# A change to a kernel

A Trainium2 kernel in Tile. Each change is traced through the code before it is run; then its result is given, and at the end why.

## The inputs

From the reference program:

~~~python
D_MODEL = 1024
BATCH = 1
SEQ = 256
DEPTH = 2
N_A = DEPTH // 2
N_B = DEPTH - N_A
HEAD_DIM = 64
CHUNK = 128
N_SG = 12
SG_WIDTH = N_SG * HEAD_DIM
DIL_PAIRS = ((128, 1), (512, 4), (2048, 16))
HEADS_PER_DIL = 4
N_DIL_HEADS = HEADS_PER_DIL * len(DIL_PAIRS)
DIL_Q_WIDTH = N_DIL_HEADS * HEAD_DIM
DIL_OUT_WIDTH = HEADS_PER_DIL * HEAD_DIM
N_MEM = 256
MEM_HEADS = 4
MEM_WIDTH = MEM_HEADS * HEAD_DIM
N_EXPERTS = 16
N_EXPERT_GROUPS = 4
EXPERTS_PER_GROUP = N_EXPERTS // N_EXPERT_GROUPS
TOP_K = 2
D_EXPERT = 1024
MOE_BLOCK = 128
ALPHA = (2 * DEPTH) ** 0.25
BETA = (8 * DEPTH) ** -0.25
LN_EPS = 1e-5
ATT_SCALE = 1.0 / math.sqrt(HEAD_DIM)
RET_HEADS = 8
RET_DK = 64
RET_DV = 128
RET_CHUNK = 128
RET_THETA = 10000.0
DSA_HEADS = 8
DSA_DIM = 64
ROT_DIM = DSA_DIM // 4
ROPE_THETA = 500000.0
IDX_HEADS = 4
IDX_DIM = 64
TOPK_MAX = 256
Q_BLOCK = 128
RWKV_HEADS = 8
RWKV_DIM = 64
DECAY_LORA = 64
AAA_LORA = 64
GATE_LORA = 128
RWKV_GN_EPS = 64e-5
D_FF = 2816
RMS_EPS = 1e-6
def setup_inputs(seed=0):
    out = dict(first_inputs(seed))
    for name, value in second_inputs(seed + 1).items():
        if name != "x":
            out[name + "_2"] = value
    return out
def setup_inputs(seed=0):
    import zlib
    import numpy as np
    out = dict(_drawn_inputs(seed))
    spreads = {}
    factors = {'sg_ln_g': 7.659,
     'sg_ln_b': 3.231,
     'norm_ffa_2': 2.7,
     'rwkv_w2_2': 8.0,
     'rwkv_a0_2': 2.848,
     'rwkv_k_k_2': 26.378,
     'rwkv_k_a_2': 5.21,
     'rwkv_ln_w_2': 16.819,
     'rwkv_ln_b_2': 23.986,
     'norm_ffb_2': 4.198,
     'norm_final_2': 22.842}
    for name, (base, spread) in spreads.items():
        noise = np.random.default_rng([zlib.crc32(name.encode()), seed]).standard_normal(out[name].shape)
        drawn = base * np.exp(spread * noise) if base else spread * noise
        out[name] = __import__('jax').numpy.asarray(drawn.astype(out[name].dtype))
    for name, factor in factors.items():
        out[name] = (out[name] * factor).astype(out[name].dtype)
    return out
~~~

## The kernel

This version passes the check below. Parts that the changes do not touch are left out, as marked.

~~~python
import math
from contextlib import ExitStack
import numpy as np
import concourse.bacc as bacc
import concourse.bass as bass
import concourse.tile as tile
from concourse import mybir
from concourse.bass_utils import run_bass_kernel_spmd
F32 = mybir.dt.float32
F32R = mybir.dt.float32r
BF = mybir.dt.bfloat16
I32 = mybir.dt.int32
# ... lines 13 to 42 left out
    same = (p[:, None, None] // 32 == c4[None, :, None])
# ... lines 44 to 66 left out
    o = 0
    for k, v in parts.items():
        off[k] = (o, v.shape[1])
        o += v.shape[1]
    table = np.ascontiguousarray(np.concatenate([v for v in parts.values()], 1).astype(f))
    lg = np.log(f(1.0) - f(2.0) ** (f(-5.0) - np.arange(8, dtype=f))).astype(f)
    rel = (np.arange(256)[None, :] - p[:, None]).astype(f)
    dec = np.where(rel[:, None, :] >= 0, np.exp(lg[None, :, None] * np.maximum(rel, 0)[:, None, :]), 0.0)
    dec = (dec * 0.125).astype(f).reshape(128, 2048)
    return table, off, np.ascontiguousarray(np.concatenate([dec, einit], 1))
class Env:
    pass
def mm3(nc, out, L, R, first, last, skip=False):
    (lh, ll), (rh, rl) = L, R
    seq = ((lh, rh), (lh, rl), (ll, rh))
    for i, (a, b) in enumerate(seq):
        m = nc.tensor.matmul(out, a, b, start=first and i == 0, stop=last and i == 2, skip_group_check=skip)
    return m
def bc(ap, axis, n):
    shape = list(ap.shape)
    idx = [slice(None)] * axis + [None] + [slice(None)] * (len(shape) - axis)
    shape.insert(axis, n)
    return ap[tuple(idx)].to_broadcast(shape)
def setup(ctx, tc, I, off):
    e = Env()
    e.tc, e.nc, e.I, e.off = tc, tc.nc, I, off
    nc = tc.nc
    P = lambda n, b, **k: ctx.enter_context(tc.tile_pool(name=n, bufs=b, **k))
    e.pool = P
    e.k = P("consts", 1)
    ident = e.k.tile([128, 128], F32, name="ident")
    nc.gpsimd.dma_start(ident, I["cst"][:, :128])
    e.c = {"ident": ident}
    e.ones = e.k.tile([128, 128], F32, name="ones")
    nc.vector.memset(e.ones, 1.0)
    e.eps = P("edge", 1, side="right").tile([128, 56], F32, name="eps")[:, :4]
    for i, v in enumerate((1e-6, 64e-5, 1e-5, -0.5 * E05)):
        nc.vector.memset(e.eps[:, i:i + 1], v)
    e.ahead, e.chain = 20000, 8000
    e.tail, e.first = (), None
    return e
def setup2(ctx, e):
    P = lambda n, b: ctx.enter_context(e.tc.tile_pool(name=n, bufs=b, reuse_waits="tile"))
    e.per = P("per", 1)
    e.w2 = [P("mw", 3), P("mwhl", 3), P("mwlo", 2)]
    ncol = e.I["cst"].shape[1] - 128
    e.cst = e.per.tile([128, ncol], F32, name="cst")
    e.c.update({k: e.cst[:, o - 128:o - 128 + w] for k, (o, w) in e.off.items() if k != "ident"})
    e.vec = e.per.tile([128, L2, NVEC], F32, name="vec")
    with e.tc.high_priority(offset=2 * e.ahead):
        e.nc.scalar.dma_start(e.vec, e.I["vecs"])
    e.half = e.per.tile([128, L2, 16], F32, name="half")
    e.less = e.per.tile([128, L2, 18], F32, name="less")
    e.gf = e.per.tile([128, D], F32, name="gf")
def constants2(e):
    e.nc.sync.dma_start(e.cst, e.I["cst"][:, 128:])
    e.nc.sync.dma_start(e.gf, bcast_row(e.I["norm_final_2"], D))
    with behind(e, e.begun):
        o = VOFF["w0"]
        e.nc.vector.tensor_scalar(e.half, e.vec[:, :, o:o + 16], 0.5, None, op0=OP.mult)
        m, k = VOFF["mu"], VOFF["k_a"] - VOFF["w0"]
        for q, x in ((e.less[:, :, 0:14], e.vec[:, :, m:m + 14]), (e.less[:, :, 14:18], e.half[:, :, k:k + 4])):
            e.nc.vector.tensor_scalar(q, x, -1.0, 1.0, op0=OP.mult, op1=OP.add)
def open_x(e, stack=None):
    e.xs = stack or ExitStack()
    p = e.xs.enter_context(e.tc.tile_pool(name="x2", bufs=1, side="right", reuse_waits="tile"))
    e.xT = p.tile([128, KD, T], F32, name="xT")
def scopes(e, kind):
    e.stack = ExitStack()
    P = lambda n, b: e.stack.enter_context(e.tc.tile_pool(name=n, bufs=b, reuse_waits="tile"))
    if kind == "ffn":
        banks(e, bank=4, sbank=2, ubank=2)
        e.rings = [e.w2, [P("fw", 3), P("fwhl", 2), P("fwlo", 3)]]
        e.act = P("fact", 2)
        e.s1 = P("fs1", 6)
        e.s2 = P("fs2", 4)
        e.s4 = P("fs4", 2)
    elif kind == "mix":
        banks(e, bank=3, abank=3, sbank=2)
        e.rings = [e.w2]
# ... lines 147 to 153 stand in the diff
    e.b4 = lambda: e.pb4.tile([128, 1024], F32, name="b4", tag="b4")
    e.y4 = lambda: e.pb4.tile([128, 4, T], F32R, name="y4", tag="b4")
    e.u1 = lambda: e.pu1.tile([128, 256], F32, name="u1")
    e.u2 = lambda: e.pu2.tile([128, 512], F32, name="u2")
    e.t4 = lambda: e.s4.tile([128, 1024], F32, name="t4")
def banks(e, **n):
    for nm, k in n.items():
        p = e.stack.enter_context(e.tc.tile_pool(name="ps" + nm, bufs=k, space=PSUM, reuse_waits="tile"))
        setattr(e, nm, lambda p=p, nm=nm: p.tile([128, 512], F32, name=nm))
def vcol(e, l, name, i):
    o = VOFF[name] + i
    return e.vec[:, l, o:o + 1]
def hcol(e, l, name, i):
    o = VOFF[name] - VOFF["w0"] + i
    return e.half[:, l, o:o + 1]
def ccol(e, l, name, i):
    o = {"mu": 0, "k_a": 14}[name] + i
    return e.less[:, l, o:o + 1]
def chunk(e, src, after=(), moving=False):
    nc = e.nc
    a = src.shape[1]
    out = []
    with e.tc.high_priority(offset=e.ahead):
        for i in range(2):
            pw, ph, pl = e.rings[i % len(e.rings)]
            w = pw.tile([128, 1024], F32, name="w")
            d = nc.sync.dma_start(w.rearrange("p (a b) -> p a b", a=a // 2), src[:, i * (a // 2):(i + 1) * (a // 2)])
            hi, lo = [turned(q, 1024, n, 32 if moving else 0) for q, n in ((ph, "whi"), (pl, "wlo"))]
            c = nc.scalar.copy(hi, w)
            with behind(e, after):
                m = nc.vector.tensor_sub(lo, w, hi.bitcast(F32))
            e.tail = (d, c, m)
            h3, l3 = [q.rearrange("p (a b) -> p a b", a=a // 2) for q in (hi, lo)]
            out += [(h3[:, k], l3[:, k]) for k in range(a // 2)]
    return out
def behind(e, tail):
    st = ExitStack()
    for i in tail:
        st.enter_context(e.tc.issue_after(i.ins))
    return st
def cols(e, wv, c0, n=256, moving=False):
    return chunk(e, wv[:, :, c0:c0 + n], (), moving)
def col(q, k):
    return q[k] if isinstance(q, list) else q[:, k]
def proj_T(e, u, h, c0=0, bank=None):
    pb = (bank or e.sbank)().rearrange("p (j t) -> p j t", j=2)
    n = len(u)
    for k in range(n):
        for j in range(2):
            mm3(e.nc, pb[:, j], [q[:, c0 + j * 128:c0 + (j + 1) * 128] for q in u[k]], [col(q, k) for q in h],
                k == 0 and j == 0, k == n - 1, skip=True)
    return pb
def proj_N(e, u, h):
    pb = e.sbank().rearrange("p (t f) -> p t f", t=2)
    n = len(u)
    for k in range(n):
        for t in range(2):
            mm3(e.nc, pb[:, t], [col(q, k)[:, t * 128:(t + 1) * 128] for q in h], u[k],
                k == 0 and t == 0, k == n - 1, skip=True)
    return pb
def rms_row(e, cols=False, bank=None):
    nc = e.nc
    s1 = e.t1()
    part = [e.t1(), e.t1()]
    for i in range(2):
        sq = e.t4()
        nc.scalar.activation(sq.rearrange("p (k t) -> p k t", k=4), e.xT[:, 4 * i:4 * i + 4], AF.Square)
        nc.vector.tensor_reduce(part[i], sq.rearrange("p (k t) -> p t k", k=4), axis=AX.X, op=OP.add)
    nc.vector.tensor_add(s1, part[0], part[1])
    pb = (bank or e.bank)()
    nc.tensor.matmul(pb[:, :T], e.ones, s1, start=True, stop=True)
    rs = e.t1()
    nc.scalar.activation(rs, pb[:, :T], AF.Sqrt, bias=e.eps[:, 0:1], scale=1.0 / D)
    nc.vector.reciprocal(rs, rs)
    if not cols:
        return rs
    pc = e.bank()
    for t in range(2):
        nc.tensor.transpose(pc[:, t * 128:(t + 1) * 128], rs[:, t * 128:(t + 1) * 128], e.c["ident"])
    rc = e.act.tile([128, 2], F32, name="rc2")
# ... lines 234 to 261 left out
def ffn(e, l, name, wi, wo):
# ... lines 263 to 266 left out
    acc = [e.bank() for _ in range(4)]
# ... lines 268 to 323 left out
def ret_stream(e, l, h, rc, g):
    nc, I = e.nc, e.I
# ... lines 326 to 332 left out
    Y = e.b4().rearrange("p (t f) -> p t f", t=2)
# ... lines 334 to 339 left out
def retention(e, l, g, src, yh, yl):
    nc, I = e.nc, e.I
    ident = e.c["ident"]
    qk, V, Y = src
    Y = Y.rearrange("p t (h v) -> p t h v", h=4)
# ... lines 345 to 348 left out
    kp = [e.u2().rearrange("p (a t) -> p a t", a=2) for _ in range(2)]
# ... lines 350 to 393 left out
    for c in range(2):
        for j in range(2):
            cur = (c, j, scores(c, j))
            if prev:
                values(*prev)
            prev = cur
# ... lines 400 to 410 left out
def dsa_stream(e, l, h, rc):
    nc, I = e.nc, e.I
    wv = I["w_in_2"][l].rearrange("(k p) f -> p k f", p=128)
    nat = [e.b4() for _ in range(2)]
# ... lines 415 to 426 left out
def dsa(e, l, src, yh, yl):
    nc, I = e.nc, e.I
# ... lines 429 to 431 left out
    qT = [e.u2().rearrange("p (a t) -> p a t", a=2) for _ in range(2)]
# ... lines 433 to 467 left out
    def select(t):
# ... lines 469 to 486 left out
        for _ in range(8):
# ... lines 488 to 507 left out
    def attend(t, a, lg):
# ... lines 509 to 519 left out
        for j in range(2):
            for kt in range(t + 1):
                nc.tensor.matmul(po[j * 64:(j + 1) * 64, a], V[:, kt], pT[:, kt, j], start=kt == 0, stop=kt == t,
                                 tile_position=(0, 64 * j))
# ... lines 524 to 529 left out
    for t in range(2):
        for a in range(4):
            cur = (t, a, probs(t, a))
            if prev:
                attend(*prev)
            prev = cur
# ... lines 536 to 540 left out
def rwkv_stream(e, l, h, rs, begun):
    nc, I = e.nc, e.I
    big = [e.t4().rearrange("p (a t) -> p a t", a=4) for _ in range(3)]
    lo = e.t2().rearrange("p (a t) -> p a t", a=2)
    sub = {}
    for n, c in enumerate(RW):
# ... lines 547 to 558 left out
def rwkv_front(e, l, sub):
    nc, I = e.nc, e.I
    ident = e.c["ident"]
    wz = e.t4()
# ... lines 563 to 572 left out
    Gs = [e.gs.tile([128, 512], F32, name="gs").rearrange("p (t k f) -> p t k f", t=2, k=2) for _ in range(4)]
# ... lines 574 to 577 left out
    for P in range(4):
# ... lines 579 to 610 left out
        nc.vector.scalar_tensor_tensor(kk, k, vcol(e, l, "k_k", P), pn[:, :256], op0=OP.mult, op1=OP.mult)
        kh = e.t1()
        nc.vector.tensor_scalar(kh, a, 1.0, hcol(e, l, "k_a", P), op0=OP.subtract, op1=OP.mult)
        nc.vector.scalar_tensor_tensor(kh, kh, 1.0, k, op0=OP.add, op1=OP.mult)
        rkp = e.t1()
        nc.vector.scalar_tensor_tensor(rkp, r, vcol(e, l, "r_k", P), kh, op0=OP.mult, op1=OP.mult)
        nc.tensor.matmul(pn[:, 256:], e.c["bones"], rkp, start=True, stop=True)
        bv = e.k1()
        nc.vector.tensor_mul(bv, pn[:, 256:], v)
        RT = e.k1()
        nc.vector.tensor_mul(c8(RT), c8(r), W[:, :, 1:33])
        bt, kt, bh, kh2 = a, kh, e.t1(), rkp
        nc.vector.scalar_tensor_tensor(bt, a, 1.0, kk, op0=OP.add, op1=OP.mult)
        nc.vector.scalar_tensor_tensor(c8(bt), c8(bt), 0.5, Wi, op0=OP.mult, op1=OP.mult)
        AT = kk
        nc.vector.scalar_tensor_tensor(c8(AT), c8(kk), -1.0, W[:, :, 0:32], op0=OP.mult, op1=OP.mult)
        nc.vector.tensor_mul(c8(kt), c8(kh), Wi)
        wc = W[:, :, 32:33].to_broadcast([128, 8, 32])
        nc.vector.tensor_mul(c8(bh), c8(bt), wc)
        nc.vector.tensor_mul(c8(kh2), c8(kt), wc)
        return RT, bv, WC, (AT, bt, kt, bh, kh2)
    def within(P, RT, bv, WC, ops):
        AT, bt, kt, bh, kh2 = ops
        ar = e.t4().rearrange("p (c h a t) -> p c h a t", c=8, h=2, a=2)
        nc.gpsimd.memset(ar, 0.0)
        for hh in range(2):
            ps = slice(hh * 64, (hh + 1) * 64)
            nc.scalar.copy(ar[ps, :, hh, 0], c8(AT)[ps])
            nc.scalar.copy(ar[ps, :, hh, 1], c8(RT)[ps])
        nat = []
        for t in range(2):
            ts = slice(t * 128, (t + 1) * 128)
            pn = e.bank().rearrange("p (a d) -> p a d", a=4)
            for i, q in enumerate((AT, bh, kh2, sub[8 + P])):
                nc.tensor.transpose(pn[:, i], q[:, ts], ident)
            n1, n2 = e.k1(), e.k1()
            nc.scalar.copy(n1, pn[:, 0:2].rearrange("p a d -> p (a d)"))
            nc.scalar.copy(n2, pn[:, 2:4].rearrange("p a d -> p (a d)"))
            nat.append((n1[:, 0:128], n1[:, 128:256], n2[:, 0:128], n2[:, 128:256]))
        pg = e.bank().rearrange("p (t k f) -> p t k f", t=2, k=2)
        for t in range(2):
            for kb, src in enumerate((kt, bt)):
                for c in range(4):
                    ch = 4 * t + c
                    nc.tensor.matmul(pg[32 * c:32 * c + 32, t, kb], src[:, ch * 32:(ch + 1) * 32],
                                     ar[:, ch].rearrange("p h a t -> p (h a t)"), start=True, stop=True,
                                     tile_position=(0, 32 * c))
        nc.scalar.copy(Gs[P], pg)
        for t in range(2):
            for c in range(4):
                dst = lt[c].rearrange("g s t -> s g t")[:, P * 4 + 2 * t:P * 4 + 2 * t + 2, :]
                nc.sync.dma_start(dst, Gs[P][32 * c:32 * c + 32, t, 1].rearrange("p (h a t) -> p h a t", h=2, a=2)[:, :, 0])
        keep[P] = (nat, RT, bv, WC)
    q = [None] * 4
    for P in range(5):
        if P < 4:
            q[P] = scaled(P)
        if P:
            within(P - 1, *q[P - 1])
    return Gs, keep, sgl
def rwkv_back(e, l, front):
    nc, I = e.nc, e.I
    ident = e.c["ident"]
    Gs, keep, sgl = front
    lt, xt = I["lscr"], I["xscr"]
    LX = e.t4()
    ltf = lt.rearrange("c g s t -> (c g) (s t)")
    for hf in range(2):
        nc.sync.dma_start(LX[hf * 64:(hf + 1) * 64], ltf)
    nc.vector.memset(LX[:, 0:1024:33], 1.0)
    LXv = LX.rearrange("p (s t) -> p s t", s=32)
    X = e.t2().rearrange("p (s t) -> p s t", s=16)
    nc.sync.dma_start(X, I["dec"][:, 2048:].rearrange("p (s t) -> p s t", s=16))
    for t in range(1, 32):
        tmp = e.t2().rearrange("p (s t) -> p s t", s=16)[:, :, :t + 1]
        nc.vector.tensor_mul(tmp, X[:, :, :t + 1], bc(LXv[:, :t + 1, t], 1, 16))
        nc.vector.tensor_reduce(X[:, :, t], tmp, axis=AX.X, op=OP.add)
    xtf = xt.rearrange("c g (f s) t -> f (c g) (s t)", f=2)
    for hf in range(2):
        nc.sync.dma_start(xtf[hf], X[hf * 64:(hf + 1) * 64].rearrange("p s t -> p (s t)"))
# ... lines 691 to 699 stand in the diff
    f = lambda q: q.rearrange("p c t -> p (c t)")
    cm = bc(e.c["cmask"], 2, 64)
    heads = [slice(0, 64), slice(64, 128)]
    MT, NA, RpT, Y = [[None, None] for _ in range(4)]
    def masks(t, P):
        an, bn, kn, vn = keep[P][0][t]
        W1 = h2(e.t1())
        nc.gpsimd.tensor_copy(W1[:, 0, 64:128], an[:, 0:64])
        nc.gpsimd.tensor_copy(W1[:, 1, 0:64], an[:, 64:128])
        EK = e.t1().rearrange("p (h c t) -> p h c t", h=2, c=4)
        g = Gs[P][:, t].rearrange("p k (h a t) -> p k h a t", h=2, a=2)
        nc.vector.tensor_mul(EK, bc(g[:, 0, :, 0], 2, 4), bc(m4("m_str"), 1, 2))
        ER = e.t2().rearrange("p (q c t) -> p q c t", q=4, c=4)
        g4 = Gs[P][:, t].rearrange("p k (h a t) -> p (k h) a t", h=2, a=2)
        nc.vector.tensor_mul(ER, bc(g4[:, :, 1], 2, 4), bc(m4("m_inc"), 1, 4))
        bm, vm = [e.t2().rearrange("p (h c d) -> p h c d", h=2, c=4) for _ in range(2)]
        for o, q in ((bm, h2(bn)), (vm, h2(vn))):
            for j in range(2):
                nc.gpsimd.tensor_tensor(o[:, j], bc(q[:, j], 1, 4), cm, op=OP.mult)
        p1 = h2(e.bank()[:, :128])
        for j in range(2):
            nc.tensor.matmul(p1[:, j], f(EK[:, j]), vn[:, heads[j]], start=True, stop=True)
        nc.scalar.copy(W1.rearrange("p h (i d) -> p (h i) d", i=2)[:, 0:4:3], p1)
        return W1, ER, bm, vm
    def solve(t, P, W1):
        EX = e.t1().rearrange("p (h c t) -> p h c t", h=2, c=4)
        nc.vector.tensor_mul(EX, bc(XC[:, 4 * P + 2 * t:4 * P + 2 * t + 2], 2, 4), bc(m4("m_blk"), 1, 2))
        p2 = h2(e.bank()[:, :256])
        for j in range(2):
            nc.tensor.matmul(p2[:, j], f(EX[:, j]), W1[:, j], start=True, stop=True)
        GQ = e.t1()
        nc.scalar.copy(GQ, p2.rearrange("p h d -> p (h d)"))
        return GQ
    def chunks(t, P, ER, bm, vm, GQ):
        if P == 0:
            MT[t] = e.t4().rearrange("p (a c k) -> p a c k", a=4, c=4)
            NA[t] = e.t4().rearrange("p (c a v) -> p c a v", c=4, a=4)
            RpT[t] = e.t2().rearrange("p (a t) -> p a t", a=4)
            Y[t] = e.t2().rearrange("p (a v) -> p a v", a=4)
        nat, RT, bv, WC = keep[P]
        an, bn, kn, vn = nat[t]
        G = (GQ[:, 64:128], GQ[:, 128:192])
        Q = (GQ[:, 0:64], GQ[:, 192:256])
        qm = e.t2().rearrange("p (h c d) -> p h c d", h=2, c=4)
        nc.vector.tensor_mul(qm, bc(GQ.rearrange("p (h d) -> p h d", h=4)[:, 0:4:3], 2, 4), bc(cm, 1, 2))
        bm, vm, qm = [q.rearrange("p h c d -> p h (c d)") for q in (bm, vm, qm)]
        bk = e.bank()
        pr, py = bk[:, 128:256], bk[:, :128]
        for j, js in enumerate(heads):
            nc.tensor.matmul(py[:, js], f(ER[:, 2 + j]), Q[j], start=True, stop=False)
            nc.tensor.matmul(py[:, js], f(ER[:, j]), vn[:, js], start=False, stop=True)
        for j, js in enumerate(heads):
            nc.tensor.matmul(pr[js], G[j], f(ER[:, 2 + j]), start=True, stop=True, tile_position=(0, 64 * j))
        nc.vector.tensor_add(RpT[t][:, P], pr, RT[:, t * 128:(t + 1) * 128])
        nc.scalar.copy(Y[t][:, P], py)
        bk = e.bank()
        pm, pN = bk[:, :256], bk[:, 256:]
        for j, js in enumerate(heads):
            nc.tensor.matmul(pm[js], G[j], bm[:, j], start=True, stop=True, tile_position=(0, 64 * j))
        for j, js in enumerate(heads):
            nc.tensor.matmul(pN[js], bn[:, js], qm[:, j], start=True, stop=False, tile_position=(0, 64 * j))
            nc.tensor.matmul(pN[js], kn[:, js], vm[:, j], start=False, stop=True, tile_position=(0, 64 * j))
        dd = e.t1().rearrange("p (c k) -> p c k", c=4)
        nc.vector.tensor_mul(dd, bc(e.c["id64"], 1, 4), bc(WC[:, 4 * t:4 * t + 4], 2, 64))
        nc.vector.tensor_add(MT[t][:, P], pm.rearrange("p (c k) -> p c k", c=4), dd)
        nc.scalar.copy(NA[t][:, :, P], pN.rearrange("p (c v) -> p c v", c=4))
    q = {}
    def stage(t, P):
        if P < 4:
            q[t, P] = masks(t, P)
        if P:
            W1, ER, bm, vm = q[t, P - 1]
# ... lines 772 to 793 stand in the diff
        nc.vector.tensor_reduce(st[:, 0], y8, axis=AX.X, op=OP.add)
        nc.vector.tensor_scalar(st[:, 0], st[:, 0], 1.0 / 64, None, op0=OP.mult)
        nc.vector.tensor_sub(y8, y8, bc(st[:, 0], 2, 64))
        sq = e.t2().rearrange("p (h d) -> p h d", h=8)
        nc.scalar.activation(sq, y8, AF.Square)
        nc.vector.tensor_reduce(st[:, 1], sq, axis=AX.X, op=OP.add)
        nc.scalar.activation(st[:, 1], st[:, 1], AF.Sqrt, bias=e.eps[:, 1:2], scale=1.0 / 64)
        nc.vector.reciprocal(st[:, 1], st[:, 1])
        nc.vector.tensor_mul(y8, y8, bc(st[:, 1], 2, 64))
        pt = e.bank().rearrange("p (a t) -> p a t", a=4)
        for P in range(4):
            nc.tensor.transpose(pt[:, P], Y[t][:, P], ident)
            nc.scalar.activation(yT[P][:, t * 128:(t + 1) * 128], pt[:, P], AF.Identity, bias=vcol(e, l, "ln_b", P),
                                 scale=vcol(e, l, "ln_w", P))
    for P in range(5):
        stage(0, P)
    stage(1, 0)
    for c in range(4):
# ... lines 812 to 818 stand in the diff
def rwkv_out(e, l, front, yT, yh, yl):
    nc, I = e.nc, e.I
    _, keep, sgl = front
    g2 = e.t2()
    nc.scalar.dma_start(g2, I["rwkv_g2_2"][l])
    for P in range(4):
        bv = keep[P][2]
        nc.vector.tensor_add(yT[P], yT[P], bv)
        pg = e.bank()
        nc.tensor.matmul(pg[:, :256], g2[:, P * 128:(P + 1) * 128], sgl, start=True, stop=True)
        nc.vector.tensor_mul(yT[P], pg[:, :256], yT[P])
        split_act(e, yT[P], yh[:, P], yl[:, P])
def mixer(e, l):
    nc, I = e.nc, e.I
    scopes(e, "mix")
    h = gain_h(e, l, "norm_mix")
    begun = [rwkv_product(e, l, h, n) for n in range(2)]
    with behind(e, e.tail[1:]):
        rs, rc = rms_row(e, cols=True)
    wv = I["w_in_2"][l].rearrange("(k p) f -> p k f", p=128)
    pr = I["p_ret_2"][l].rearrange("(k p) f -> p k f", p=128)
    pd = I["p_dsa_2"][l].rearrange("(k p) f -> p k f", p=128)
    pw = I["p_rwkv_2"][l].rearrange("(k p) f -> p k f", p=128)
    wo = I["w_out_2"][l].rearrange("(k p) f -> p k f", p=128)
    v = lambda q: q.rearrange("p (j t) -> p j t", j=2)
    rs2 = bc(rs, 1, 2)
    def gates(b):
        gb = [e.b4() for _ in range(2)]
        gt = [gb[c // 2][:, 512 * (c % 2):512 * (c % 2) + 512] for c in range(4)]
        for c in range(4):
            pb = proj_T(e, cols(e, wv, GATE0 + b * 1024 + c * 256), h)
            nc.vector.tensor_mul(v(gt[c]), pb, rs2)
            nc.scalar.activation(gt[c], gt[c], AF.Tanh, scale=0.5)
        return gt
    def branch(gt, w, y, n, m):
        for c in range(4):
            if c * 256 % n == 0:
                u = cols(e, w, c * 256, n)
            pb = proj_T(e, u, y, c * 256 % n)
            nc.vector.scalar_tensor_tensor(v(gt[c]), v(gt[c]), 1.0, pb, op0=OP.add, op1=OP.mult)
            if m is not None:
                nc.vector.tensor_add(m[c], m[c], gt[c])
        return m or gt
    xsp = I["xspill"].rearrange("p (k t) -> p k t", k=KD)
    nc.gpsimd.dma_start(xsp, e.xT)
    e.xs.close()
    us = ExitStack()
    e.stack.enter_context(e.tc.tile_pool(name="b4pad", bufs=1)).tile([128, 32], F32, name="b4pad")
    for st, nm, name, n in ((e.stack, "pb4", "b4", 11), (e.stack, "pk", "keep", 24), (e.stack, "gs", "gs", 4),
                            (us, "pu1", "pu1", 2), (us, "pu2", "pu2", 10)):
        setattr(e, nm, st.enter_context(e.tc.tile_pool(name=name, bufs=n, reuse_waits="tile")))
    rw = rwkv_stream(e, l, h, rs, begun)
    gd = gates(1)
    ds = dsa_stream(e, l, h, rc)
    gr = gates(0)
    rt = [ret_stream(e, l, h, rc, g) for g in range(2)]
    with e.tc.high_priority(offset=e.chain):
        front = rwkv_front(e, l, rw)
        yd = [e.y4() for i in range(2)]
        dsa(e, l, ds, *yd)
        yT = rwkv_back(e, l, front)
        yr = [[None, None], [None, None]]
        for g in range(2):
            yr[0][g], yr[1][g] = e.y4(), e.y4()
            retention(e, l, g, rt[g], yr[0][g], yr[1][g])
    yr8 = [[q[k // 4][:, k % 4] for k in range(8)] for q in yr]
    us.close()
    open_x(e)
    nc.gpsimd.dma_start(e.xT, xsp)
    m = branch(gd, pd, yd, 512, None)
    m = branch(gr, pr, yr8, 256, m)
    gw = gates(2)
    yw = [e.y4() for i in range(2)]
    with e.tc.high_priority(offset=e.ahead):
        rwkv_out(e, l, front, yT, *yw)
    m = branch(gw, pw, yw, 512, m)
    mg = [[e.y4(), e.y4()] for _ in range(2)]
    mg8 = [[q[k // 4][:, k % 4] for k in range(8)] for q in mg]
    for c in range(4):
        hi, lo = [q[c // 2][:, 2 * (c % 2):2 * (c % 2) + 2] for q in mg]
# ... lines 899 to 928 left out
    P = lambda n, b: ctx.enter_context(e.tc.tile_pool(name=n, bufs=b, reuse_waits="tile"))
# ... lines 930 to 948 left out
    nc, I = e.nc, e.I
# ... lines 950 to 969 left out
    P = lambda n, b: e.stack.enter_context(e.tc.tile_pool(name=n, bufs=b, reuse_waits="tile"))
    if kind == "att":
        banks(e, bank=2, obank=4, sbank=2)
        e.whl = P("whl1", 4)
        e.wlo = P("wlo1", 4)
        e.act = P("act1", 2)
        e.s2 = P("as2", 2)
# ... lines 977 to 981 left out
    e.t2 = lambda: e.s2.tile([128, 512], F32, name="t2")
def bcast_row(ap, n):
    return bass.AP(tensor=ap.tensor, offset=ap.offset, ap=[[0, 128], [1, n]])
def rows(pool, queue, srcs, n):
    out = []
    for i, s in enumerate(srcs):
# ... lines 988 to 1006 left out
    with e.tc.high_priority(offset=e.ahead):
# ... lines 1008 to 1013 left out
    with e.tc.high_priority(offset=e.ahead):
# ... lines 1015 to 1022 left out
def transposes(e, xs, bank, evac):
    pt = [bank().rearrange("p (a t) -> p a t", a=2) for _ in range(4)]
# ... lines 1025 to 1062 left out
    nc, I = e.nc, e.I
# ... lines 1064 to 1085 left out
def keep_clock(e, after, n):
    pb = e.fbank()
    with e.tc.issue_after(after.ins):
        for _ in range(n):
# ... lines 1090 to 1093 left out
def mem_attention(e, qmT, oh, ol):
# ... lines 1095 to 1111 left out
    def attend(pr, t, p):
# ... lines 1113 to 1122 left out
        for m in range(2):
            for j in range(2):
                js = slice(64 * j, 64 * j + 64)
                hd = 2 * pr + j
                nc.tensor.matmul(po[js], mv[:, m, hd * 64:(hd + 1) * 64], pT[pr][:, j, m], start=m == 0, stop=m == 1,
                                 tile_position=(0, 64 * j))
        split_act(e, po, oh[:, pr], ol[:, pr])
    prev = None
    for pr in range(2):
        for t in range(2):
            cur = (pr, t, probs(pr, t))
            if prev:
                attend(*prev)
            prev = cur
    attend(*prev)
def out_proj(e, w, parts):
# ... lines 1139 to 1141 left out
    for i, (k0, a) in enumerate(parts):
# ... lines 1143 to 1148 left out
        with e.tc.high_priority(offset=e.ahead):
# ... lines 1150 to 1154 left out
        for z, (j, t, n) in enumerate(order):
# ... lines 1156 to 1165 left out
def attn_a(e):
    nc, I = e.nc, e.I
# ... lines 1168 to 1190 left out
    with e.tc.high_priority(offset=e.ahead):
# ... lines 1192 to 1215 left out
    with e.tc.high_priority(offset=e.chain):
# ... lines 1217 to 1225 left out
        for pr in range(6):
            pb = e.bank()[:, :T].rearrange("p (t f) -> p t f", t=2)
            for t in range(2):
                for j in range(2):
                    gi = 2 * pr + j
                    nc.tensor.matmul(pb[64 * j:64 * j + 64, t], gv[t][:, gi * 64:(gi + 1) * 64], sw[:, gi],
                                     start=True, stop=True, tile_position=(0, 64 * j))
# ... lines 1233 to 1243 left out
def attn_b(e):
    nc, I = e.nc, e.I
# ... lines 1246 to 1271 left out
    with e.tc.high_priority(offset=e.ahead):
# ... lines 1273 to 1287 left out
    def scores(c, t):
        nk = 128 * (t + 1)
        S = act.tile([128, 4, 256], F32, name="S")[:, :, :nk]
        hs = slice(4 * c, 4 * c + 4)
        for a in range(2):
            ps = e.obank()[:, :2 * nk].rearrange("p (h k) -> p h k", h=2)
            nc.tensor.matmul(ps, q[c][:, a, t * 128:(t + 1) * 128], k[c][:, a, :, :nk], start=True, stop=True)
            for j in range(2):
                nc.vector.scalar_tensor_tensor(S[:, 2 * a + j], rel[:, c, 256 - nk:], float(SLOPES[4 * c + 2 * a + j]),
                                               ps[:, j], op0=OP.mult, op1=OP.add)
        nc.vector.tensor_reduce(nm[:, t, hs], S, axis=AX.X, op=OP.max, negate=True)
        for j in range(4):
            hd = 4 * c + j
            nc.scalar.activation(S[:, j], S[:, j], AF.Exp, bias=nm[:, t, hd:hd + 1], accum_out=l[:, t, hd:hd + 1])
        return S
    def turn(c, t, S):
        for kt in range(t + 1):
            pp = e.bank().rearrange("p (h q) -> p h q", h=4)
            for j in range(4):
                nc.tensor.transpose(pp[:, j], S[:, j, kt * 128:(kt + 1) * 128], ident)
# ... lines 1308 to 1342 left out
    with e.tc.high_priority(offset=e.chain):
# ... lines 1344 to 1359 left out
    with e.tc.high_priority(offset=e.chain):
        for c in range(1, 3):
            for t in range(2):
                cur = (c, t, scores(c, t))
# ... lines 1364 to 1366 left out
                prev = cur
# ... lines 1368 to 1387 left out
def route(e, l, xT, norm):
# ... lines 1389 to 1397 left out
    for k in range(KD):
        g = 32 * (k % 4)
        nc.tensor.matmul(pq[g:g + 32], wg[:, k], xT[:, k], start=k < 4, stop=k >= 4,
                         skip_group_check=True, tile_position=(0, g))
# ... lines 1402 to 1407 left out
    for t, (mu, rs, nm) in enumerate(norm):
        nc.vector.scalar_tensor_tensor(sh[:, t], e.wsb[l][:, :16], nm, e.wsb[l][:, 16:], op0=OP.mult, op1=OP.add)
    nc.vector.tensor_reduce(pl, pt.rearrange("p t (g f) -> p t f g", g=4)[:, :, :16], axis=AX.X, op=OP.add)
    for t, (mu, rs, nm) in enumerate(norm):
# ... lines 1412 to 1420 left out
    s4 = sel.rearrange("p t (g i j) -> p t g i j", g=4, i=2)
    nc.vector.tensor_tensor(hi, sel[:, :, 0::2], sel[:, :, 1::2], op=OP.max)
    nc.vector.tensor_add(cc[:, :, :, 0], s4[:, :, :, 0, 0], s4[:, :, :, 0, 1])
    nc.vector.tensor_add(cc[:, :, :, 1], s4[:, :, :, 1, 0], s4[:, :, :, 1, 1])
# ... lines 1425 to 1464 left out
def moe(e, l, done, kv):
    nc, I, tc = e.nc, e.I, e.tc
# ... lines 1467 to 1469 left out
    P = lambda nm: st.enter_context(tc.tile_pool(name=nm, bufs=1, reuse_waits="tile"))
# ... lines 1471 to 1481 left out
    tiles = [(w, x, u) for pr in range(8) for w in ("w_gate", "w_up", "w_down") for u in range(4)
             for x in (2 * pr, 2 * pr + 1)]
    loaded, turn, slots = {}, [0], e.ring + 3
# ... lines 1485 to 1512 left out
    with behind(e, (taken,)):
        for t, x in enumerate(e.xn):
# ... lines 1515 to 1523 left out
    for after, n in zip((done, *steps), CLOCK):
# ... lines 1525 to 1559 left out
    def residual():
        for n in range(2):
            sl = slice(n * 512, (n + 1) * 512)
            gb = [e.fbank() for _ in range(2)]
# ... lines 1564 to 1586 left out
    def product(lhs):
        pb = [e.bank(), e.bank()]
        for u in range(4):
            ws = []
            for _ in range(2):
# ... lines 1592 to 1600 left out
            for j, k, n, sl in parts:
                for i in range(2):
                    m = nc.tensor.matmul(pb[n][64 * i:64 * i + 64], lhs(k, i), ws[i][j][:, sl],
                                         start=k == 0, stop=k == KD - 1, tile_position=(0, 64 * i))
# ... lines 1605 to 1611 left out
    for pr in range(8):
# ... lines 1613 to 1651 left out
        py = product(lambda k, i: aT[:, k, 64 * i:64 * i + 64])
# ... lines 1653 to 1657 left out
        for n in range(2):
            sl = slice(n * 512, (n + 1) * 512)
            last = pr == 7 and n
            copied = nc.scalar.copy(y[:, sl], py[n])
# ... lines 1662 to 1676 left out
    for t, n in enumerate(norm):
# ... lines 1678 to 1687 left out
def moe_overflow(e, l, gate, pos, mi, parts, a, yacc):
    nc, I, tc = e.nc, e.I, e.tc
    cnt = nc.values_load(mi[0:1, 0:1], min_val=0, max_val=T)
    with tc.If(cnt > CAP):
        with ExitStack() as st:
            P = lambda n, b: st.enter_context(tc.tile_pool(name=n, bufs=b))
            w1, o1 = P("ovw", 1), P("ov", 1)
            for r in range(1, T // CAP):
                with tc.For_i(0, 16) as ex:
# ... lines 1697 to 1740 left out
                    py = prod(I["w_down"], lambda k: aT[:, k])
                    for n in range(2):
                        nc.scalar.copy(a[:, n * 512:(n + 1) * 512], py[n][:CAP])
# ... lines 1744 to 1754 left out
def final_norm(e, out):
    nc = e.nc
    warm(e, AF.Sqrt, e.done)
    pt = [[b() for g in range(2)] for b in (e.sbank, e.ubank)]
    yo = [e.act.tile([128, D], F32, name="yo", bufs=2) for _ in range(2)]
    z = [e.act.tile([128, 512], F32, name="z", bufs=2) for _ in range(2)]
    ss = e.act.tile([128, 2, 2], F32, name="fss")
    for g in range(2):
        for t in range(2):
            with e.tc.high_priority(offset=e.ahead):
                for a in range(4):
                    nc.tensor.transpose(pt[t][g][:, a * 128:(a + 1) * 128], e.xT[:, 4 * g + a, t * 128:(t + 1) * 128],
                                        e.c["ident"])
            nc.scalar.activation(e.t2(), pt[t][g], AF.Square, accum_out=ss[:, t, g:g + 1])
            if g == 0:
                nc.vector.tensor_mul(z[t], pt[t][0], e.gf[:, :512])
    rs = e.act.tile([128, 2], F32, name="frs")
    nc.vector.tensor_reduce(rs, ss, axis=AX.X, op=OP.add)
    nc.scalar.activation(rs, rs, AF.Sqrt, bias=e.eps[:, 0:1], scale=1.0 / D)
    nc.vector.reciprocal(rs, rs)
    for t in range(2):
        r = rs[:, t:t + 1]
        nc.scalar.activation(yo[t][:, :512], z[t], AF.Copy, scale=r)
        nc.vector.scalar_tensor_tensor(yo[t][:, 512:], pt[t][1], r, e.gf[:, 512:], op0=OP.mult, op1=OP.mult)
        for g in range(2):
            (nc.scalar, nc.sync)[g].dma_start(out[0][t * 128:(t + 1) * 128, g * 512:(g + 1) * 512],
                                              yo[t][:, g * 512:(g + 1) * 512])
    e.stack.close()
def emit(tc, I, out, off):
    with ExitStack() as ctx:
        e = setup(ctx, tc, I, off)
        e.overflow = True
        nc = tc.nc
        with ExitStack() as c1:
            setup1(c1, e)
            moe(e, 0, attn_a(e), True)
            moe(e, 1, attn_b(e), False)
            open_x(e, e.late)
            e.stack = ExitStack()
            banks(e, fbank=2, bank=4)
            to_transposed(e)
            e.stack.close()
        setup2(ctx, e)
        for l in range(L2):
            ffn(e, l, "norm_ffa", I["ffa_w_in_2"][l], I["ffa_w_out_2"][l])
            if l == 0:
                constants2(e)
            mixer(e, l)
            ffn(e, l, "norm_ffb", I["ffb_w_in_2"][l], I["ffb_w_out_2"][l])
        final_norm(e, out)
        e.xs.close()
def host_vecs(inp):
    out = []
    for l in range(L2):
        cols = []
        for n, w in VEC:
            key = (n if n.startswith("norm") else "rwkv_" + n) + "_2"
            cols.append(np.asarray(inp[key][l]).reshape(w, 128).T)
        out.append(np.concatenate(cols, 1))
    return np.ascontiguousarray(np.stack(out, 1))
DIRECT = ("x", "w_in_a", "w_out_a", "sg_ln_g", "sg_ln_b", "sg_b", "w_in_b", "w_out_b", "w_k_shared", "w_v_shared",
          "w_mem_k", "w_mem_v", "ln1_g", "ln1_b", "ln2_g", "ln2_b", "w_router", "b_router", "w_gate", "w_up", "w_down",
          "ffa_w_in_2", "ffa_w_out_2", "w_in_2", "rwkv_w2_2", "rwkv_a2_2", "rwkv_g2_2", "p_ret_2", "p_dsa_2",
          "p_rwkv_2", "w_out_2", "ffb_w_in_2", "ffb_w_out_2",
          "norm_final_2")
def host_arrays(inputs):
    inp = {k: np.asarray(v) for k, v in inputs.items()}
    arr = {n: np.ascontiguousarray(inp[n]) for n in DIRECT}
    table, off, dec = constant_tables()
    dtab, rtab = block1_tables()
    arr.update(cst=table, dec=dec, dtab=dtab, route=rtab)
    arr["vecs"] = host_vecs(inp)
    ln = [np.stack([inp[n][l].reshape(KD, 128).T for n in ("ln1_g", "ln1_b", "ln2_g", "ln2_b")], 1) for l in range(2)]
    arr["lnv"] = np.ascontiguousarray(np.stack(ln, 1))
    pair = lambda x: x.reshape(4, 128, 2).transpose(1, 0, 2).reshape(128, KD)
    ln = [np.stack([pair(inp[n][l]) for n in ("ln1_g", "ln1_b")], 1) for l in range(2)]
    arr["lnp"] = np.ascontiguousarray(np.stack(ln, 1))
    arr["xT0"] = np.ascontiguousarray(inp["x"][0].T)
    arr["memT"] = np.ascontiguousarray(inp["mem"][0].T)
    arr["sgwT"] = np.ascontiguousarray(inp["sg_w"][0].transpose(2, 0, 1))
    return arr, off
def kernel(**inputs):
    arr, off = host_arrays(inputs)
    nc = bacc.Bacc("TRN2", target_bir_lowering=False, num_devices=1, dynamic_dma_scratch_size=8192)
    feeds, I = {}, {}
    for n, a in arr.items():
        name = f"in_{n}_dram"
        feeds[name] = a
        I[n] = nc.dram_tensor(name, a.shape, mybir.dt.from_np(a.dtype), kind="ExternalInput").ap()
    out = nc.dram_tensor("out_0_dram", (1, T, D), F32, kind="ExternalOutput").ap()
    for n in ("lscr", "xscr"):
        I[n] = nc.dram_tensor(n, (4, 16, 32, 32), F32, kind="Internal").ap()
    I["xspill"] = nc.dram_tensor("xspill", (128, KD * T), F32, kind="Internal").ap()
    with tile.TileContext(nc, schedule_with_timeline_sim=True) as tc:
        emit(tc, I, out, off)
    r = run_bass_kernel_spmd(nc, [feeds], core_ids=[0])
    return r.results[0]["out_0_dram"]
~~~

## The check

Each version is built for the chip and then run in the instruction-level simulator with its race detector on. The run must end, and the outputs must be finite and agree with the reference within bounds. A version can fail by a data race, a semaphore race, a deadlock, NaN or inf, wrong values, a read of memory that it has not written, or a refusal by the build. The simulator fills memory that was never written with NaN and refuses most reads of bytes that still belong to an earlier tile. Tile gives a tile its slot at its first write; tiles of one tag take their slots in the order in which the code first writes them, while other ready work may be reordered; a deadlock over slots is found when the kernel is built. The race detector takes semaphore waits and drains, with what follows from them, as order. Queue order serves between TensorE's matmuls and transposes, except in the row-tile case below; on another engine it does not order a compute instruction's write after an earlier compute instruction's read, whatever the distance. It also counts as data races, when nothing orders them, two engines on one PSUM bank and 32-partition quadrant, reads included; two matmuls from different row tiles of one tiling mode into one bank and quadrant; and two Pool instructions in which different Q7 cores both read or both write the same 16 partitions, the cores being counted from each operand's start partition. A wait on an engine's compute instruction covers its earlier compute instructions. Most reads of SBUF or PSUM bytes last written under another tensor's name are refused, padding included.

## Change 1, to the kernel above

~~~diff
--- before.py
+++ after.py
@@ -147,7 +147,7 @@
         e.act = P("act", 2)
         e.s1 = P("s1", 12)
         e.s2 = P("s2", 8)
-        e.s4 = P("s4", 5)
+        e.s4 = P("s4", 6)
     e.t1 = lambda n=256: e.s1.tile([128, 264], F32, name="t1")[:, :n]
     e.k1 = lambda: e.pk.tile([128, 256], F32, name="k1")
     e.t2 = lambda n=512: e.s2.tile([128, 514], F32, name="t2")[:, :n]
@@ -691,9 +691,11 @@
     XC = e.t2().rearrange("p (g t) -> p g t", g=16)
     for c in range(4):
         nc.sync.dma_start(XC[32 * c:32 * c + 32], xt[c].rearrange("g s t -> s g t"))
-    S2 = e.t4()
-    nc.gpsimd.memset(S2, 0.0)
-    S = [S2[:, i * 512:(i + 1) * 512].rearrange("p (a v) -> p a v", a=4) for i in range(2)]
+    S = []
+    for _ in range(3):
+        S2 = e.t4()
+        nc.gpsimd.memset(S2, 0.0)
+        S += [S2[:, i * 512:(i + 1) * 512].rearrange("p (a v) -> p a v", a=4) for i in range(2)]
     m4 = lambda n: e.c[n].rearrange("p (c t) -> p c t", c=4)
     yT = [e.t1() for _ in range(4)]
     h2 = lambda q: q.rearrange("p (h d) -> p h d", h=2)
@@ -772,22 +774,23 @@
             chunks(t, P - 1, ER, bm, vm, solve(t, P - 1, W1))
     py = [None, None]
     def step(t, c):
-        if c == 0:
-            py[t] = e.bank().rearrange("p (a v) -> p a v", a=4)
         ch = 4 * t + c
-        cur, nxt = S[ch % 2], S[(ch + 1) % 2]
+        cur, nxt = S[ch % 6], S[(ch + 1) % 6]
+        pS = e.bank()[:, :256].rearrange("p (a v) -> p a v", a=4)
         for P in range(4):
-            nc.tensor.matmul(py[t][32 * c:32 * c + 32, P], RpT[t][:, P, 32 * c:32 * c + 32], cur[:, P],
-                             start=True, stop=True, tile_position=(0, 32 * c))
-        if ch < 7:
-            pS = e.bank()[:, :256].rearrange("p (a v) -> p a v", a=4)
-            for P in range(4):
-                for j, js in enumerate(heads):
-                    nc.tensor.matmul(pS[js, P], MT[t][:, P, c], cur[:, P, js], start=True, stop=True,
-                                     tile_position=(0, 64 * j))
-            for js in heads:
-                nc.vector.tensor_add(nxt[js, :, js], pS[js], NA[t][js, c])
+            for j, js in enumerate(heads):
+                nc.tensor.matmul(pS[js, P], MT[t][:, P, c], cur[:, P, js], start=True, stop=True,
+                                 tile_position=(0, 64 * j))
+        for js in heads:
+            nc.vector.tensor_add(nxt[js, :, js], pS[js], NA[t][js, c])
+    def outputs(t):
+        py[t] = e.bank().rearrange("p (a v) -> p a v", a=4)
+        for P in range(4):
+            for c in range(4):
+                nc.tensor.matmul(py[t][32 * c:32 * c + 32, P], RpT[t][:, P, 32 * c:32 * c + 32], S[(4 * t + c) % 6][:, P],
+                                 start=True, stop=True, tile_position=(0, 32 * c))
     def norm(t):
+        outputs(t)
         nc.vector.tensor_add(Y[t], Y[t], py[t])
         y8 = Y[t].rearrange("p a (h d) -> p (a h) d", h=2)
         st = e.act.tile([128, 3, 8], F32, name="gst")
@@ -812,7 +815,7 @@
         step(0, c)
         stage(1, c + 1)
     norm(0)
-    for c in range(4):
+    for c in range(3):
         step(1, c)
     norm(1)
     return yT
~~~

### Trace

1. The hunks, in order.
 - `e.s4` goes from 5 to 6 slots of tag `t4`; each slot is [128, 1024] F32, 4096 bytes per partition.
 - The state ring goes from one `t4` tile with two halves to three `t4` tiles with six halves, each tile zeroed on Pool.
 - `step` loses its output matmuls, no longer takes `py[t]`, indexes modulo 6, and always makes `pS` from tag `bank`.
 - `outputs(t)` is new. It takes one `bank` tile and runs 16 matmuls that read `RpT[t]` and four states.
 - `norm(t)` calls `outputs(t)` first.
 - The second loop runs `range(3)`.

2. Do the ring indices give the right states? At ch=0, `cur` is S[0], all zero, and `nxt` is S[1]. At ch=3, S[3] goes to S[4]. `outputs(0)` reads S[0], S[1], S[2], S[3], which are states 0 to 3. Then ch=4 writes S[5], ch=5 writes S[0] (state 6), and ch=6 reads S[0] and writes S[1] (state 7). `outputs(1)` reads indices 4, 5, 0, 1, which are states 4 to 7. The old `ch < 7` guard skipped only the update at ch=7, and `range(3)` skips the same one. The values agree.

3. Are off-diagonal bytes defined? `nxt[js, :, js]` writes only the two diagonal blocks. The memset covers all 1024 columns of each of the three tiles, so the other blocks are zero. Reusing S[0] and S[1] rewrites the same diagonal blocks. The overwrites come after the reads of `outputs(0)` in the code, and Tile records that write-after-read dependency. This closes.

4. Are the PSUM writes in `outputs` legal? The output is `py[t][32*c:32*c+32, P]`, with tile position `(0, 32*c)`. The row tile is always 0. The column tile follows the output's start partition, as the Trainium skill's TensorE page requires. For one c, the four P write disjoint columns of one quadrant, each with `start=True`. Clearing the written-bits keeps the data, and nothing accumulates here. The four c fill partitions 0 to 127, so the later vector add reads only written bytes.

5. Is `pS` safe? `pS[js, P]` uses column tiles 0 and 64, with all 128 rows in K. Each vector add reads 64 partitions after its matmuls, under Tile's waits. Operands stay F32 on both sides. The memsets are in SBUF, which Pool may write.

6. Slots of `t4`. First writes in `rwkv_back` come as LX, three state tiles, MT[0], NA[0], MT[1], NA[1]. LX dies once the inverse is formed. The old set live together was S2, MT[0], NA[0], MT[1], NA[1]: five tiles in five slots. The new set is three state tiles plus MT[0], NA[0], MT[1], NA[1]: seven tiles in six slots. MT[1] takes the sixth. NA[1] has to wait for a release.

7. Which tile can be released for NA[1]? Tiles A (S[0], S[1]) and C (S[4], S[5]) are read by `outputs(1)`. Tile B (S[2], S[3]) is read by `outputs(0)`. MT[0] and NA[0] are last read in `step(0,3)`, through `MT[t][:, P, c]` and `NA[t][js, c]`. The earliest release is therefore after `step(0,3)`.

8. Where is NA[1] first written? The loop issues `step(0,0)`, `stage(1,1)`, `step(0,1)`, `stage(1,2)`, `step(0,2)`, `stage(1,3)`, `step(0,3)`, `stage(1,4)`. `stage(1,1)` calls `chunks(1,0)`, whose last line is `nc.scalar.copy(NA[t][:, :, P], pN...)`. This is before `step(0,3)`. Can `step(0,3)` run ahead? It has no data dependency on `chunks(1, ...)`, but it needs a `bank` tile.

9. Banks. `banks(e, bank=3, abank=3, sbank=2)` gives tag `bank` three slots, first written in code order.
 - `chunks(1,0)`: `pm` and `pN` share one bank. The copy out of `pN` waits for NA[1], so slot one is held.
 - `step(0,1)` uses another slot and frees it through the vector adds. `masks(1,2)` and `solve(1,1)` also free theirs.
 - `chunks(1,1)`: its second `bk` holds slot two, because its copy also targets NA[1].
 - `step(0,2)` uses the third slot and frees it. `masks(1,3)`, `solve(1,2)` and the first `bk` of `chunks(1,2)` use it in turn.
 - `chunks(1,2)`: its second `bk` takes the third slot, and its `pN` copy waits on NA[1].
 - `step(0,3)`: `pS` finds no bank.

10. The circle follows. `pS` of `step(0,3)` waits for a bank; the banks wait for the copies into NA[1]; NA[1] waits for MT[0] or NA[0]; those wait for `step(0,3)`. Dropping the long-held `py[0]` freed one bank, but three pending `pN` banks use all three.

11. Slots of `t2` (eight). RpT[0] was last read in `step(0,3)` and is now read in `outputs(0)`, after `stage(1,4)`. During `stage(1,2)`, XC, RpT[0], Y[0], RpT[1], Y[1], ER, bm and vm already fill eight. The new mask tiles and `qm` then compete for what the chunk frees. Strict order makes this tight before the change too: vm of the next P precedes `qm`, while the old vm still waits for `qm`. So the real allocator may leave more freedom than the plain count shows. The change only lengthens RpT[0]'s hold. This keeps some doubt on step 9, whose bank order rests on the same rule.

12. Space: one more `t4` slot adds 4 KiB per partition. The full SBUF total cannot be formed because pool lines are left out.

13. Weighing: arithmetic, zero regions, row tiles and ring order close. The strongest finding is seven overlapping `t4` tiles in six slots, with the release behind a bank request that three pending evacuations can block. The forecast is a deadlock over slots at build, tempered by the doubt in step 11.

Verdict before the run: it deadlocks (chance of passing: 27 in 100).

### Result

The version deadlocked.

~~~text
DeadlockException: Deadlock detected!
Tile t4_12919 (needed by I-12943, InstTensorCopy from kernel.py::767) is waiting for a slot of tag 't4' (without tag= or offset=, a tile's tag is its name) of pool 's4' (bufs=6); all of that tag's slots are held by t4_12668, t4_12670, t4_12672, t4_12719, t4_12720, t4_12918.
Tile bank_13058 (needed by I-13059, InstMatmult from kernel.py::782) is waiting for a slot of tag 'bank' (without tag= or offset=, a tile's tag is its name) of pool 'psbank' (bufs=3); all of that tag's slots are held by bank_12933, bank_12990, bank_13047.
Tile t2_13036 (needed by I-13037, InstTensorTensor from kernel.py::746) is waiting for a slot of tag 't2' (without tag= or offset=, a tile's tag is its name) of pool 's2' (bufs=8); all of that tag's slots are held by t2_12721, t2_12722, t2_12920, t2_12921, t2_12963, t2_13017, t2_13019, t2_13020.
Tile wlo_14169 (needed by I-14171, InstTensorTensor from kernel.py::184) is waiting for a slot of tag 'wlo' (without tag= or offset=, a tile's tag is its name) of pool 'mwlo' (bufs=2); all of that tag's slots are held by wlo_14103, wlo_14109.
Tile w_14250 (needed by I-14251, InstDMACopy from kernel.py::180) is waiting for a slot of tag 'w' (without tag= or offset=, a tile's tag is its name) of pool 'mw' (bufs=3); all of that tag's slots are held by w_14166, w_14172, w_14244.
Tile whi_14174 (needed by I-14176, InstTensorCopy from kernel.py::182) is waiting for a slot of tag 'whi' (without tag= or offset=, a tile's tag is its name) of pool 'mwhl' (bufs=3); all of that tag's slots are held by whi_14102, whi_14108, whi_14168.
If the tiles on a line above must be live at the same time, raise bufs= for their tag or give some of them another tag.
  line 1851, in kernel: with tile.TileContext(nc, schedule_with_timeline_sim=True) as tc:
~~~

## Trying a fix

Step 10 found this circle. `t4_12919` is NA[1], wanted at line 767 while six `t4` slots are held; `bank_13058` is `pS` of line 782, shut out by `bank_12933`, `bank_12990` and `bank_13047`. Four state halves suffice if `outputs(0)` precedes `step(0,3)`, which needs no seventh slot.

~~~diff
--- before.py
+++ after.py
@@ -693,5 +693,5 @@
         nc.sync.dma_start(XC[32 * c:32 * c + 32], xt[c].rearrange("g s t -> s g t"))
     S = []
-    for _ in range(3):
+    for _ in range(2):
         S2 = e.t4()
         nc.gpsimd.memset(S2, 0.0)
@@ -776,5 +776,5 @@
     def step(t, c):
         ch = 4 * t + c
-        cur, nxt = S[ch % 6], S[(ch + 1) % 6]
+        cur, nxt = S[ch % 4], S[(ch + 1) % 4]
         pS = e.bank()[:, :256].rearrange("p (a v) -> p a v", a=4)
         for P in range(4):
@@ -784,13 +784,14 @@
         for js in heads:
             nc.vector.tensor_add(nxt[js, :, js], pS[js], NA[t][js, c])
+        if c == 2:
+            outputs(t)
     def outputs(t):
         py[t] = e.bank().rearrange("p (a v) -> p a v", a=4)
         for P in range(4):
             for c in range(4):
-                nc.tensor.matmul(py[t][32 * c:32 * c + 32, P], RpT[t][:, P, 32 * c:32 * c + 32], S[(4 * t + c) % 6][:, P],
+                nc.tensor.matmul(py[t][32 * c:32 * c + 32, P], RpT[t][:, P, 32 * c:32 * c + 32], S[c][:, P],
                                  start=True, stop=True, tile_position=(0, 32 * c))
+        nc.vector.tensor_add(Y[t], Y[t], py[t])
     def norm(t):
-        outputs(t)
-        nc.vector.tensor_add(Y[t], Y[t], py[t])
         y8 = Y[t].rearrange("p a (h d) -> p (a h) d", h=2)
         st = e.act.tile([128, 3, 8], F32, name="gst")
~~~

Two state tiles and MT, NA for both halves make six `t4` tiles in six slots, once LX is free. `outputs(0)` now follows `step(0,2)`, so RpT[0] is released before `qm` of `chunks(1,2)` needs a `t2` slot, and its bank is emptied at once. States 4 to 7 overwrite halves already read, under Tile's waits. The risks are the sixth slot's space and an order in left-out lines; both look small. Chance of passing: 86 in 100.

The patched version passed the check.

The run confirms that four state halves in six `t4` slots pass the check; the patched version was not run on a chip. The patch cures the fault. It gives up two state halves and the place of `outputs(0)` after `stage(1,4)`: its 16 matmuls now come between `step(0,2)` and `step(0,3)`, whose state write into `S[0]` must wait for the four of them that read `S[0]`. The run did not test the smaller ring and the moved call apart; the smaller ring needs the moved call, since `step(0,3)` now overwrites state 0.

## Why change 1 failed

When all slots of a tag are held, a tile gets one only when an earlier tile of its tag is released, and tiles of one tag are first written in code order. So the instruction that releases a slot must not itself wait, directly or through the slots of another tag, for the tile that needs that slot. Both halves come from the stated slot rules.

Before the change, one state tile with `MT` and `NA` of both halves made five live `t4` tiles in five slots, so `NA[1]` needed only the end of `LX` and no release by `step(0,3)`.

On a chip. The build stops while the instructions are being ordered, so no program exists and nothing reaches a chip.

The trace in hindsight. Steps 6 to 10 decided it, and they hold. Step 9 leaves out that the `pN` matmuls of `chunks(1,2)` also wait for `qm`, which the `t2` line shows; step 11 had seen that contention. The result settles step 11's doubt about the banks: the three that are held fit the ones that step 9 names. The `t2` line lists no tile older than `RpT[0]`, so `XC`, which step 11 counts, was already released: its last reader had run ahead of code order.

The patched version keeps eight `t2` slots but reads `RpT[0]` for the last time earlier, so its pass does not show whether the longer hold would have been harmless alone. On step 12, the build of the patched version shows that the sixth `t4` slot fits.

To carry over. When a ring in a shared tag grows, count every tile of that tag live before the first release. Then check whether the releasing instruction needs a later tile of the same tag, or a slot of another tag, such as a PSUM bank, whose holders wait for the missing slot.
